# A change to a kernel

A Trainium2 kernel in Tile. Each change is traced through the code before it is run; then its result is given, and at the end why.

## The inputs

From the reference program:

~~~python
D_MODEL = 1024
BATCH = 1
SEQ = 512
DEPTH = 1
CHUNK = 64
EPS = 1e-6
RWKV_HEAD = 64
RWKV_HEADS = 8
RWKV_WIDTH = RWKV_HEADS * RWKV_HEAD
DECAY_LORA = 64
ICLR_LORA = 64
GATE_LORA = 128
GN_EPS = 64e-5
MLSTM_HEADS = 4
MLSTM_DK = 64
MLSTM_DV = 128
MLSTM_QK = MLSTM_HEADS * MLSTM_DK
MLSTM_WIDTH = MLSTM_HEADS * MLSTM_DV
CONV_WIDTH = 4
GATE_SOFTCAP = 15.0
MIX_WIDTH = RWKV_WIDTH + MLSTM_WIDTH
RWKV_COLS = 3 * RWKV_WIDTH + DECAY_LORA + ICLR_LORA + GATE_LORA
MLSTM_COLS = 2 * MLSTM_QK + 2 * MLSTM_WIDTH + 2 * MLSTM_HEADS
IN_COLS = RWKV_COLS + MLSTM_COLS
N_GROUPS = 4
EXPERTS_PER_GROUP = 8
N_EXPERTS = N_GROUPS * EXPERTS_PER_GROUP
TOP_K = 2
D_EXPERT = 256
D_CONV = D_MODEL
CONV_WIDTH_2 = 31
SSM_EXPAND = 2
D_INNER = SSM_EXPAND * D_MODEL
HEAD_DIM = 64
N_SSM_HEADS = D_INNER // HEAD_DIM
D_STATE = 128
SSM_CONV_WIDTH = 4
D_XBC = D_INNER + 2 * N_GROUPS * D_STATE
D_FF = ((8 * D_MODEL // 3 + 255) // 256) * 256
NORM_EPS = 1e-6
LN_EPS = 1e-5
def setup_inputs(seed=0):
    out = dict(first_inputs(seed))
    for name, value in second_inputs(seed + 1).items():
        if name != "x":
            out[name + "_2"] = value
    return out
def setup_inputs(seed=0):
    import zlib
    import numpy as np
    out = dict(_drawn_inputs(seed))
    spreads = {}
    factors = {'ada_b': 4.462,
     'mix_norm_w': 7.935,
     'rwkv_w_up': 22.04,
     'rwkv_k_k': 200.0,
     'rwkv_k_a': 4.494,
     'rwkv_gn_w': 64.0,
     'rwkv_gn_b': 200.0,
     'mlstm_conv_b': 200.0,
     'mlstm_i_b': 64.0,
     'mlstm_hn_w': 64.0,
     'ffn_norm_w': 31.816,
     'moe_b_group': 64.0,
     'moe_b_router': 64.0,
     'b_ada_mix_2': 5.571,
     'conv_dw_b_2': 8.0,
     'conv_ln_w_2': 3.976,
     'conv_ln_b_2': 35.732,
     'ssm_conv_b_2': 8.0,
     'd_skip_2': 8.0,
     'ssm_norm_w_2': 3.068,
     'b_ada_ffn_2': 4.781,
     'rwkv_w0': 8.0,
     'mlstm_conv_w': 8.0,
     'mlstm_f_b': 8.0}
    for name, (base, spread) in spreads.items():
        noise = np.random.default_rng([zlib.crc32(name.encode()), seed]).standard_normal(out[name].shape)
        drawn = base * np.exp(spread * noise) if base else spread * noise
        out[name] = __import__('jax').numpy.asarray(drawn.astype(out[name].dtype))
    for name, factor in factors.items():
        out[name] = (out[name] * factor).astype(out[name].dtype)
    return out
~~~

## The kernel

This version passes the check below. Parts that the changes do not touch are left out, as marked.

~~~python
import math
from contextlib import ExitStack, contextmanager
import concourse.bass as bass
import concourse.tile as tile
from concourse import mybir
from concourse._compat import with_exitstack
F32 = mybir.dt.float32
F32R = mybir.dt.float32r
I32 = mybir.dt.int32
AF = mybir.ActivationFunctionType
ALU = mybir.AluOpType
AX = mybir.AxisListType
PSUM = bass.MemoryType.PSUM
DRAM = bass.MemoryType.DRAM
NK = 8
NT = 4
DECAY = math.exp(-0.5)
class Kern:
    def __init__(self, ctx, tc, a):
        self.ctx, self.tc, self.nc, self.a = ctx, tc, tc.nc, a
        self.pc = self.pg = ctx.enter_context(tc.tile_pool(name="const", bufs=1))
        self.pw = ctx.enter_context(tc.tile_pool(name="weights", bufs=1))
        self.pb = None
        self.nb = {}
        self.ps = ctx.enter_context(tc.tile_pool(name="psum", bufs=1, space=PSUM))
        self.pd = ctx.enter_context(tc.tile_pool(name="dram", bufs=1, space=DRAM))
        self.cols, self.rows = {}, {}
        self.bg, self.credit = {}, {}
        self.uid = 0
        self.consts()
    @contextmanager
    def stage(self, name, **nb):
        with self.tc.tile_pool(name=name, bufs=1, reuse_waits="tile") as pool:
            self.pb = self.pc = pool
            self.nb = nb
            yield
    LATER = (600, 0)
    @contextmanager
    def right(self, name):
        with self.tc.tile_pool(name=name, bufs=1, side="right", reuse_waits="tile") as pool:
            yield pool
    def later(self, gen, q=0):
        self.bg.setdefault(q, []).append(gen)
# ... lines 44 to 56 left out
    def drain(self, q=0):
        while self.bg.get(q):
            self.pump(1, q)
    def u(self, shape=(128, 512), dt=F32, name="u"):
        return self.pb.tile(list(shape), dt, name=name, tag="u2", bufs=self.nb["u2"])
    def v4(self, shape, dt=F32, name="v"):
        return self.pb.tile(list(shape), dt, name=name, tag="v4", bufs=self.nb["v4"])
    def half(self, shape, dt=F32, name="half"):
        return self.pr.tile(list(shape), dt, name=name, tag="h8", bufs=1)
    def r(self, shape, dt=F32, name="r", bufs=1):
        return self.pb.tile(list(shape), dt, name=name, tag="r_" + name, bufs=bufs)
    def big(self, shape=(128, 8, 512), dt=F32, name="big"):
        return self.pg.tile(list(shape), dt, name=name, tag="big", bufs=2)
    def keep(self, shape, dt=F32, name="keep"):
        self.uid += 1
        return self.pg.tile(list(shape), dt, name="%s_%d" % (name, self.uid))
    def mm(self, shape=(128, 512), name="mm"):
        return self.ps.tile(list(shape), F32, name=name, tag="mm", bufs=3)
    def pt(self, shape=(128, 512), name="pt"):
        return self.ps.tile(list(shape), F32, name=name, tag="pt", bufs=5)
    def spill(self, t):
        d = self.pd.tile([128, 512], F32, name="spill%d" % self.uid)
        self.uid += 1
        self.nc.gpsimd.dma_start(d, t)
        return d
    def fetch(self, d):
        t = self.u(name="fetch")
        self.nc.gpsimd.dma_start(t, d)
        return t
    def consts(self):
        nc, pc = self.nc, self.pc
        g = nc.gpsimd
        self.ones = pc.tile([128, 128], F32, name="ones")
        g.memset(self.ones, 1.0)
        self.ident = pc.tile([128, 128], F32, name="ident")
        g.affine_select(self.ident, self.ones, pattern=[[1, 128]], base=0, channel_multiplier=-1,
                        compare_op=ALU.is_equal, fill=0.0)
        self.eps = pc.tile([128, 1], F32, name="eps")
        g.memset(self.eps, 1e-6)
        self.mhalf = pc.tile([128, 16], F32, name="mhalf")
        g.memset(self.mhalf, -0.5)
    def sheet(self, items, pool, q=None):
        nc = self.nc
        cur, at, groups = None, 0, []
# ... lines 101 to 113 left out
        for t, rows, parts in groups:
# ... lines 115 to 117 left out
            c = pool.tile([128, rows], F32, name="cols%d" % self.uid)
# ... lines 119 to 124 left out
    DEEP = dict(wraw=8, whi=5, wlo=5)
    def wload(self, w, n0, width, k0=0, nk=NK, deep=False):
        m = nk * width
        if deep:
            get = lambda t, dt: self.pm.tile([128, 1024], dt, name="m" + t, tag="m" + t, bufs=self.DEEP[t])
        else:
            get = lambda t, dt: self.pw.tile([128, 1024], dt, name=t, tag=t, bufs=3 if t == "wraw" else 2)
        raw = get("wraw", F32)
        src = w[k0 * 128:(k0 + nk) * 128, n0:n0 + width].rearrange("(k p) n -> p k n", p=128)
        self.loaded = self.nc.sync.dma_start(raw[:, :m].rearrange("p (k n) -> p k n", n=width), src).ins
        return raw, get, m, width
    def wcut(self, block):
        raw, get, m, width = block
        hi, lo = get("whi", F32R), get("wlo", F32R)
        self.nc.scalar.activation(hi[:, :m], raw[:, :m], AF.Copy)
        self.nc.vector.tensor_tensor(lo[:, :m], raw[:, :m], hi[:, :m].bitcast(F32), op=ALU.subtract)
        return tuple(t[:, :m].rearrange("p (k n) -> p k n", n=width) for t in (hi, lo))
    def wblock(self, *args, **kw):
        return self.wcut(self.wload(*args, **kw))
    def wraw(self, src, nk):
        raw = self.pw.tile([128, 1024], F32, name="wraw", tag="wraw", bufs=3)
        r = raw.rearrange("p (k n) -> p k n", k=nk)
        self.nc.sync.dma_start(r, src)
        return r
    def split(self, hi, lo, src):
        self.nc.scalar.activation(hi, src, AF.Copy)
        self.nc.vector.tensor_tensor(lo, src, hi.bitcast(F32), op=ALU.subtract)
    def mm3(self, out, lh, ll, rh, rl, start=True, stop=True):
        t = self.nc.tensor
        t.matmul(out, lh, rh, start=start, stop=False)
        t.matmul(out, lh, rl, start=False, stop=False)
        t.matmul(out, ll, rh, start=False, stop=stop)
    def proj_f(self, out, w, m0, mw, x, nk=NK):
        for k in range(nk):
            self.mm3(out, w[0][:, k, m0:m0 + mw], w[1][:, k, m0:m0 + mw], x[0][:, k], x[1][:, k],
                     start=(k == 0), stop=(k == nk - 1))
    def silu_c(self, name):
        t = self.keep([128, 8], name="silu")
        self.nc.scalar.activation(t, self.cols[name], AF.Silu)
        return t
    def ada_acc(self, cs, w, n0, width=1024):
        nc = self.nc
        V = nc.vector
        acc = self.v4([128, 1024], name="acc") if width == 1024 else self.u(name="acc")
# ... lines 169 to 186 left out
        for acc in self.ada_acc(cs, w, n0 + k0 * 128, kn * 128):
# ... lines 188 to 196 left out
    def ada_row(self, cs, w, n0, b, name, scale_by=None):
        nc = self.nc
        for acc in self.ada_acc(cs, w, n0):
            yield
        dst = self.pd.tile([1, 1024], F32, name="row_" + name)
# ... lines 202 to 216 left out
    def row(self, name):
        r = self.v4([128, 1024], name="row")
        self.nc.gpsimd.dma_start(r, self.rows[name].to_broadcast([128, 1024]))
        return r
    def rstd(self, xs):
        nc = self.nc
        st = self.pb.tile([128, 4], F32, name="rstd", tag="stat", bufs=8)
        for j in range(2):
            junk = self.u(name="junk")
            nc.scalar.activation(junk, xs[j], AF.Square, accum_out=st[:, j:j + 1])
        nc.vector.tensor_tensor(st[:, 2:3], st[:, 0:1], st[:, 1:2], op=ALU.add)
        nc.vector.tensor_scalar(st[:, 2:3], st[:, 2:3], 1.0 / 1024, 1e-6, op0=ALU.mult, op1=ALU.add)
        nc.gpsimd.tensor_tensor(st[:, 3:4], st[:, 2:3], self.mhalf[:, 0:1], op=ALU.pow)
        return st[:, 3:4]
    def to_features(self, xs):
        out = []
        for k in range(NK):
# ... lines 234 to 257 left out
    def spread(self, col4):
        p = self.pt(name="spread")
        for t in range(NT):
            self.nc.tensor.matmul(p[:, t * 128:(t + 1) * 128], col4[:, t:t + 1].to_broadcast([128, 128]), self.ident,
                                  start=True, stop=True)
        return p
    def residual(self, xsrc, w, y, gate, dst=None, nk=NK, features=True, dstT=None, logits=None, mul=None, back=False,
                 each=None):
        nc = self.nc
        Te = nc.tensor
# ... lines 268 to 270 left out
        for j in range(4):
# ... lines 272 to 274 left out
            for n, k0 in enumerate(reversed(ks) if back else ks):
                kn = min(4, nk - k0)
                hi, lo = self.wblock(w, c0, 256, k0, kn)
                for t in range(NT):
                    s = slice(t * 128, (t + 1) * 128)
                    for k in range(kn):
                        xh, xl = y[0][k0 + k][:, s], y[1][k0 + k][:, s]
                        first = n == 0 and k == 0 and t % 2 == 0
                        last = n == len(ks) - 1 and k == kn - 1
                        o = ps[t // 2][:, t % 2]
                        Te.matmul(o, xh, hi[:, k], start=first, stop=False, skip_group_check=True)
                        Te.matmul(o, xl, hi[:, k], start=False, stop=False, skip_group_check=True)
                        Te.matmul(o, xh, lo[:, k], start=False, stop=last, skip_group_check=True)
                self.pump(2)
                if each is not None:
                    each()
            g = gate[:, None, c0:c0 + 256].to_broadcast([128, 2, 256])
            row = []
            for i in range(2):
                x = self.u([128, 2, 256], name="xres")
                nc.sync.dma_start(x, view(xsrc, 2 * i, c0))
                y_ = self.u([128, 2, 256], name="gy")
                nc.vector.tensor_tensor(y_, ps[i], g, op=ALU.mult)
                nc.vector.tensor_tensor(x, x, y_, op=ALU.add)
                for t in range(2):
                    nc.scalar.activation(y_[:, t], x[:, t], AF.Square, accum_out=ss[:, j, 2 * i + t:2 * i + t + 1])
                if dst is not None:
                    nc.gpsimd.dma_start(view(dst, 2 * i, c0), x)
                row.append(x)
            pieces.append(row)
            for k in range(2 * j, 2 * j + 2):
# ... lines 306 to 312 left out
                if k % 2:
                    nc.vector.tensor_copy(h, p)
                else:
                    nc.scalar.activation(h, p, AF.Copy)
                xT.append(h)
                if dstT is not None:
                    nc.gpsimd.dma_start(dstT[k], h)
                if logits is not None:
                    pl, wl = logits
                    for t in range(NT):
                        Te.matmul(pl[:, t], h[:, t * 128:(t + 1) * 128], wl[:, k], start=(k == 0 and t == 0),
                                  stop=(k == 7), skip_group_check=True)
            if mul is not None:
                for x in row:
                    nc.vector.tensor_tensor(x, x, mul[:, None, c0:c0 + 256].to_broadcast([128, 2, 256]), op=ALU.mult)
# ... lines 328 to 331 left out
    def log1pexp(self, out, z, sign):
        V, A = self.nc.vector, self.nc.scalar
        sh = [128, z.shape[1], z.shape[2]]
        t = lambda nm: self.pb.tile(sh, F32, name=nm, tag=nm, bufs=1)
# ... lines 336 to 338 left out
        V.tensor_scalar(w, e, 2.0, None, op0=ALU.add)
        V.reciprocal(w, w)
        V.tensor_tensor(w, w, e, op=ALU.mult)
        V.tensor_tensor(w2, w, w, op=ALU.mult)
        cs = [2.0 / (2 * k + 1) for k in range(9)]
        V.tensor_scalar(p, w2, cs[8], cs[7], op0=ALU.mult, op1=ALU.add)
# ... lines 345 to 347 left out
        V.tensor_tensor(p, p, w, op=ALU.mult)
        if sign > 0:
            V.scalar_tensor_tensor(out, z, 0.0, p, op0=ALU.max, op1=ALU.add)
        else:
            V.scalar_tensor_tensor(out, z, 0.0, p, op0=ALU.min, op1=ALU.subtract)
def vec(ap):
    return ap.rearrange("o (r c) -> (o r) c", c=128)
def taps(ap):
    return ap.rearrange("o j (r c) -> (o j r) c", c=128)
class RWKV:
    HEADS = (slice(0, 64), slice(64, 128))
    PACE = 1
    def __init__(self, K, h, w_in):
        self.K, self.h, self.w = K, h, w_in
        nc, pc = K.nc, K.pr
        g = nc.gpsimd
        P = lambda n, w=128: pc.tile([128, w], F32, name=n)
# ... lines 365 to 390 left out
        self.pcs = pc.tile([128, 4, 8], F32, name="rw_pc")
        self.lora = [K.u(name="lora") for _ in range(2)]
        for j, n in enumerate(("rwkv_w_up", "rwkv_a_up")):
            g.memset(self.lora[j], 0.0)
            nc.sync.dma_start(self.lora[j][j * 64:j * 64 + 64], K.a[n][0])
    def shifted(self, i, name, out=None):
        K, nc = self.K, self.K.nc
        wb = K.wblock(self.w, i * 128, 128)
        p = K.mm(name="pin")
        K.proj_f(p, wb, 0, 128, self.h)
        u = K.u([128, 8, 64], name=name) if out is None else out
        p3 = p.rearrange("p (c t) -> p c t", t=64)
        mu = K.cols["mu"][:, i:i + 1]
# ... lines 404 to 408 left out
    def project(self):
        K, nc = self.K, self.K.nc
        V, A, Te = nc.vector, nc.scalar, nc.tensor
# ... lines 412 to 439 left out
        for p in range(4):
            c1 = lambda n: K.cols[n][:, p:p + 1]
            q5 = K.pr.tile([128, 8, 5, 64], F32, name="q5", tag="q5", bufs=4)
# ... lines 443 to 445 left out
            L = sg[p]
            V.tensor_tensor_scan(L, self.rst, L, 0.0, op0=ALU.mult, op1=ALU.add)
            Pt = K.pr.tile([128, 8, 65], F32, name="P", tag="Ppad", bufs=2)
# ... lines 449 to 463 left out
            V.scalar_tensor_tensor(k2, flat(ur), c1("r_k"), k2, op0=ALU.mult, op1=ALU.mult)
            pb = K.pt(name="pbon")
            Te.matmul(pb, self.mhead, k2, start=True, stop=True)
            self.shifted(8 + p, "uv", out=q5[:, :, 4])
            bv = K.u(name="bv")
            V.tensor_tensor(c3(bv), c3(pb), q5[:, :, 4], op=ALU.mult)
            self.q5.append(q5)
            self.bv.append(K.spill(bv))
    def pair(self, out, lhsT, rhs, start=True, stop=True):
        for s in self.HEADS:
            self.K.nc.tensor.matmul(out[s], lhsT[s], rhs[s], start=start, stop=stop)
    def solve(self):
        K, nc = self.K, self.K.nc
        V, A_, g = nc.vector, nc.scalar, nc.gpsimd
# ... lines 478 to 487 left out
        A = K.v4([128, 32, 32], name="Amat")
        T = self.T = K.v4([128, 32, 32], name="Tmat")
        tmp = K.v4([128, 32, 32], name="Ttmp")
        qs = self.qs = [(slice(q * 32, q * 32 + 32), slice((q % 2) * 32, (q % 2) * 32 + 32)) for q in range(4)]
        for q, f in qs:
# ... lines 493 to 502 left out
    def join(self):
        K, nc = self.K, self.K.nc
        V, g = nc.vector, nc.gpsimd
        AT, T, qs = self.AT, self.T, self.qs
        DD = K.big([128, 2, 32, 64], name="DD")
# ... lines 508 to 517 left out
        for p in range(4):
# ... lines 519 to 522 left out
            X = K.u([128, 8, 64], name="X")
# ... lines 524 to 531 left out
    def scan(self):
        K, nc = self.K, self.K.nc
        V, A, Te, g = nc.vector, nc.scalar, nc.tensor, nc.gpsimd
        tile = lambda n, w=128, b=4: K.pr.tile([128, w], F32, name=n, tag="rw_" + n, bufs=b)
        self.Y = [K.u(name="yr") for _ in range(4)]
        NX = 4
        x4s, bts = [], []
        for i in range(NX):
            x4 = K.u([128, 4, 128], name="x4")
            bt = K.pr.tile([128, 128], F32, name="rw_bt%d" % i)
# ... lines 542 to 549 left out
        def prep(n):
# ... lines 551 to 565 left out
            MT = tile("MT", 128, 5)
# ... lines 567 to 571 left out
        def first(n):
            c, p = divmod(n, 4)
            s1, MT, al, BT = units[n][:4]
            q1 = K.mm([128, 512], name="pq1")
            o = q1[:, 0:128]
            Te.matmul(o, BT, s1[:, 256:384], start=True, stop=(c == 0))
            if c:
                Te.matmul(o, al, St[p], start=False, stop=True)
            R1 = tile("R1")
            A.activation(R1, o, AF.Copy)
            units[n][4:6] = [q1, R1]
        def second(n):
            c, p = divmod(n, 4)
            q1, R1 = units[n][4:6]
            o = q1[:, 128:256]
            Te.matmul(o, self.TT[:, p * 8 + c], R1, start=True, stop=True)
            SA = tile("SA")
            A.activation(SA, o, AF.Copy, scale=-1.0)
            units[n][6] = SA
        def third(n):
# ... lines 592 to 603 left out
            if c < 7:
                Sn = tile("St", 128, 6)
                pcc = self.pcs[:, p, c:c + 1]
                if c:
                    StP = tile("StP", 128, 3)
                    A.activation(StP, St[p], AF.Copy, scale=pcc)
                    V.scalar_tensor_tensor(Sn, o, pcc, StP, op0=ALU.mult, op1=ALU.add)
                else:
                    V.tensor_scalar(Sn, o, pcc, None, op0=ALU.mult)
                St[p] = Sn
# ... lines 614 to 631 left out
        for _ in self.finish(1):
            pass
    def finish(self, half):
        K, nc = self.K, self.K.nc
        V, A, Te = nc.vector, nc.scalar, nc.tensor
# ... lines 637 to 672 left out
class MLSTM:
    def __init__(self, K, h, w_in):
        self.K, self.h, self.w = K, h, w_in
        nc, pc, g = K.nc, K.pc, K.nc.gpsimd
        self.pick = pc.tile([128, 4, 4], F32, name="ml_pick")
# ... lines 678 to 680 left out
        self.neg = pc.tile([128, 128], F32, name="ml_neg")
# ... lines 682 to 684 left out
        self.gb = pc.tile([128, 8], F32, name="ml_gb")
        for j, n in enumerate(("mlstm_i_b", "mlstm_f_b")):
            nc.sync.dma_start(self.gb[:, j * 4:j * 4 + 4], K.a[n].to_broadcast([128, 4]))
    def proj(self, c0, width=128):
        K = self.K
        wb = K.wblock(self.w, 1792 + c0, width)
        p = K.mm(name="pin")
        K.proj_f(p[0:width], wb, 0, width, self.h)
        K.pump(3, 1)
        return p
    def project(self):
        K, nc = self.K, self.K.nc
        V, A, Te = nc.vector, nc.scalar, nc.tensor
# ... lines 698 to 700 left out
        gt = K.pc.tile([128, 4, 8], F32, name="gt")
# ... lines 702 to 706 left out
        V.tensor_scalar(gt, gt, 15.0, None, op0=ALU.mult)
# ... lines 708 to 718 left out
        for i in range(4):
            p = self.proj(i * 128)
            acc = K.u(name="qk")
            w = lambda j: K.cols["cw"][:, j * 4 + i:j * 4 + i + 1]
            A.activation(acc, p, AF.Identity, scale=w(3), bias=K.cols["cb"][:, i:i + 1])
            for j in range(3):
                d = 3 - j
                V.scalar_tensor_tensor(acc[:, d:], p[:, 0:512 - d], w(j), acc[:, d:], op0=ALU.mult, op1=ALU.add)
            A.activation(acc, acc, AF.Silu)
            self.qk.append(acc)
        self.v = [K.u(name="mv") for _ in range(4)]
        for j in range(2):
# ... lines 731 to 750 left out
    def decays(self):
        K, nc = self.K, self.K.nc
        V, Te = nc.vector, nc.tensor
# ... lines 754 to 757 left out
        V.tensor_tensor_scan(m, lf, li, 0.0, op0=ALU.add, op1=ALU.max)
# ... lines 759 to 768 left out
        colb = K.pc.tile([128, 4, 4], F32, name="ml_colb")
        V.tensor_copy(colb, pcb)
        self.m, self.rows, self.colb = m, rows, colb
    def mix(self, Y):
        K, nc = self.K, self.K.nc
        V, A, Te = nc.vector, nc.scalar, nc.tensor
# ... lines 775 to 808 left out
        V.tensor_tensor(em, ms, em, op=ALU.max)
# ... lines 810 to 819 left out
        rs = K.pc.tile([128, 2, 16], F32, name="ml_rs")
# ... lines 821 to 831 left out
def first_mixer(K):
    nc, a = K.nc, K.a
    V, A, Te = nc.vector, nc.scalar, nc.tensor
    K.sheet([("c", vec(a["c"])), ("c2", vec(a["c_2"])), ("ada_b", vec(a["ada_b"])), ("nw", vec(a["mix_norm_w"]))], K.pg, nc.sync)
    cs, cs2 = K.silu_c("c"), K.silu_c("c2")
    K.cs2 = cs2
# ... lines 838 to 840 left out
    for n0, b, name, by in sections:
        K.later(K.ada_cols(cs, ada_w, n0, b, name, by, part=0))
    K.drain()
    xs = []
    for t in range(NT):
        xs.append([K.u(name="x") for _ in range(2)])
        for j in range(2):
            nc.sync.dma_start(xs[t][j], a["x"][0, t * 128:(t + 1) * 128, j * 512:(j + 1) * 512])
    for t in range(NT):
        r = K.rstd(xs[t])
        for x in xs[t]:
            V.tensor_scalar(x, x, r, None, op0=ALU.mult)
    xT = K.to_features(xs)
    for n0, b, name, by in sections:
        K.later(K.ada_cols(cs, ada_w, n0, b, name, by, part=1))
# ... lines 856 to 870 left out
    K.later(K.ada_row(cs, ada_w, 3072, row(3), "shift_f"))
    K.later(K.ada_cols(cs, ada_w, 5120, part(5), "gate_f"))
    K.later(K.ada_cols(cs2, w2, 1024, K.cols["b2"][:, 8:16], "scale_m2", K.cols["nw2"]))
    K.later(K.ada_cols(cs2, w2, 0, K.cols["b2"][:, 0:8], "shift_m2"))
    K.later(K.ada_row(cs2, w2, 2048, a["b_ada_mix_2"][0:1, 2048:3072], "gate_m2"))
    with K.right("rwkv") as K.pr:
# ... lines 877 to 883 left out
        Y = {}
# ... lines 885 to 896 left out
    x1 = [K.pd.tile([128, 512], F32, name="x1_%d" % k) for k in range(NK)]
    moe = MoE(K, x1)
    K.pm = K.late.enter_context(K.right("moe_weights"))
    moe.router()
    gate = K.row("gate_m")
    pl = K.pt([128, 4, 36], name="plog")
    scr, shr = K.row("scale_f"), K.row("shift_f")
    pieces, rstd, _ = K.residual(a["x"][0], a["w_out"][0], (his, los), gate, dstT=x1, logits=(pl, moe.wr), mul=scr,
                                 back=True, each=moe.prefetch)
    moe.prefetch_rest()
    moe.take(pieces, rstd, pl, shr)
    return moe
class MoE:
    CAP = 64
    def __init__(self, K, x1):
        self.K, self.x1 = K, x1
        self.ahead = []
    def router(self):
        K, nc, a = self.K, self.K.nc, self.K.a
        V, G, Te = nc.vector, nc.gpsimd, nc.tensor
# ... lines 917 to 922 left out
        self.before = K.pc.tile([128, 128], F32, name="before")
        G.affine_select(self.before, K.ones, pattern=[[1, 128]], base=0, channel_multiplier=-1,
                        compare_op=ALU.is_gt, fill=0.0)
        K.sheet([("scale_f", vec(K.rows["scale_f"])), ("shift_f", vec(K.rows["shift_f"]))], K.pc)
        self.wr = wr = K.u([128, 8, 36], name="wr")
        for w, s, n in (("moe_w_group", 0, 4), ("moe_w_router", 4, 32)):
            nc.sync.dma_start(wr[:, :, s:s + n], a[w][0].rearrange("(k p) n -> p k n", p=128))
        br = K.pc.tile([128, 36], F32, name="br")
        nc.sync.dma_start(br[:, 0:4], a["moe_b_group"].to_broadcast([128, 4]))
        nc.sync.dma_start(br[:, 4:36], a["moe_b_router"].to_broadcast([128, 32]))
        p = K.pt([128, 36], name="plc")
        for k in range(8):
            Te.matmul(p, K.cols["shift_f"][:, k:k + 1].to_broadcast([128, 128]), wr[:, k], start=(k == 0), stop=(k == 7))
        self.lc = K.pc.tile([128, 36], F32, name="lconst")
        V.tensor_tensor(self.lc, p, br, op=ALU.add)
        V.tensor_tensor(wr, wr, K.cols["scale_f"][:, :, None].to_broadcast([128, 8, 36]), op=ALU.mult)
    def first_max(self, vals, n, name):
        K, V = self.K, self.K.nc.vector
# ... lines 941 to 944 left out
        V.tensor_tensor(eq, vals, mx.to_broadcast(sh), op=ALU.is_equal)
        rev = self.rev[:, None, 32 - n:].to_broadcast(sh)
        V.tensor_tensor(eq, eq, rev, op=ALU.mult)
# ... lines 948 to 950 left out
        V.tensor_tensor(oh, rev, t.to_broadcast(sh), op=ALU.is_equal)
        return oh, mx
    def take(self, pieces, rstd, pl, shr):
        K, nc = self.K, self.K.nc
        V, A, G, Te = nc.vector, nc.scalar, nc.gpsimd, nc.tensor
# ... lines 956 to 958 left out
        M = self.route(lg)
# ... lines 960 to 976 left out
    def route(self, lg):
        K, nc = self.K, self.K.nc
        V, A, Te = nc.vector, nc.scalar, nc.tensor
# ... lines 980 to 990 left out
        O = []
# ... lines 992 to 995 left out
        M = K.r([128, 4, 32], name="M")
        V.tensor_tensor(M, O[0], O[1], op=ALU.add)
        self.later = (gl, gm, m1, m2, O)
        return M
    def rank(self, M):
        K, nc = self.K, self.K.nc
        V, Te = nc.vector, nc.tensor
        pr = K.pt([128, 5, 32], name="prank")
        flat = lambda x: x.rearrange("p t e -> p (t e)")
        Te.matmul(flat(pr[:, 0:4]), self.before, flat(M), start=True, stop=False, skip_group_check=True)
        for n in range(3, -1, -1):
            Te.matmul(flat(pr[:, 4 - n:5]), K.ones, flat(M[:, 0:n + 1]), start=False, stop=(n == 0),
                      skip_group_check=True)
        self.rm = K.keep([128, 4, 32], name="rankm")
        V.scalar_tensor_tensor(self.rm, pr[:, 0:4], 1.0, M, op0=ALU.add, op1=ALU.mult)
        self.pr = pr
    def weigh(self):
        K, nc = self.K, self.K.nc
        V, A = nc.vector, nc.scalar
# ... lines 1015 to 1023 left out
        V.tensor_tensor(ex, gl, gm.to_broadcast([128, 4, 4]), op=ALU.subtract)
# ... lines 1025 to 1030 left out
        V.tensor_tensor(e, m2, m1, op=ALU.subtract)
        A.activation(e, e, AF.Exp)
        w1 = K.r([128, 4, 1], name="w1")
        V.tensor_scalar(w1, e, 1.0, None, op0=ALU.add)
# ... lines 1035 to 1038 left out
        V.tensor_scalar(fits, rank, float(self.CAP), None, op0=ALU.is_lt)
        slot = K.r([128, 4, 32], name="slot")
        V.tensor_tensor(slot, rank, self.e64[:, None, :].to_broadcast([128, 4, 32]), op=ALU.add)
        V.tensor_tensor(slot, slot, fits, op=ALU.mult)
# ... lines 1043 to 1046 left out
        for j in range(2):
# ... lines 1048 to 1055 left out
            if j == 0:
                V.tensor_copy(self.over, q2)
            else:
                V.tensor_tensor(self.over, self.over, q2, op=ALU.add)
            V.tensor_tensor(q, O[j], fits, op=ALU.mult)
# ... lines 1061 to 1063 left out
    def onehot(self, g):
        K = self.K
        oh = K.pm.tile([128, 4, 4, 64], F32R, name="oh", tag="oh", bufs=1)
        K.nc.vector.tensor_tensor(oh, self.io[:, None, None, :].to_broadcast([128, 4, 4, 64]),
                                  self.rm[:, :, 4 * g:4 * g + 4, None].to_broadcast([128, 4, 4, 64]), op=ALU.is_equal)
        return oh
    def gather(self, g):
        K, nc = self.K, self.K.nc
        V, A, Te = nc.vector, nc.scalar, nc.tensor
        oh = self.oh
        xs = K.pb.tile([128, 8, 4, 2, 64], F32R, name="xs", tag="xs", bufs=2)
        for part, src in enumerate((self.hhi, self.hlo)):
            for k2 in range(4):
                p = K.pt([128, 2, 4, 64], name="pxs")
                for i in range(2):
                    k = k2 * 2 + i
                    for t in range(NT):
                        Te.matmul(p[:, i], src[:, t, k * 128:(k + 1) * 128], oh[:, t],
                                  start=(t == 0), stop=(t == NT - 1))
                A.activation(xs[:, k2 * 2:k2 * 2 + 2, :, part], p, AF.Copy)
                if part == 1 and k2 == 3 and g < 7:
                    self.oh = self.onehot(g + 1)
                yield xs
    def blocks(self):
        wg, wu, wd = (self.K.a[n][0] for n in ("moe_w_gate", "moe_w_up", "moe_w_down"))
        for e in range(32):
            for w in (wg, wu):
                for kh in range(2):
                    yield w[e], 0, 256, kh * 4, 4
            for j in range(2):
                yield wd[e], j * 512, 512, 0, 2
    FIRST = "DDDDDSSDDD"
    def load(self):
        if self.n == 0:
            self.todo = self.blocks()
        deep = self.FIRST[self.n] == "D" if self.n < len(self.FIRST) else self.n % 3 != 1
        self.n += 1
        self.ahead.append(self.K.wload(*next(self.todo), deep=deep))
    def prefetch(self):
        self.seen += 1
        if self.seen > self.START and self.n < 5:
            with self.K.tc.issue_after(self.K.loaded):
                self.load()
            self.ahead[-1] = self.K.wcut(self.ahead[-1])
    START = 6
    n, seen = 0, 0
    def prefetch_rest(self):
        while self.n < len(self.FIRST):
            with self.K.tc.issue_after(self.K.loaded):
                self.load()
            if self.n in (6, 7):
                self.ahead[-1] = self.K.wcut(self.ahead[-1])
    def block(self):
        if not self.ahead:
            self.load()
        b = self.ahead.pop(0)
        return b if len(b) == 2 else self.K.wcut(b)
    def experts(self):
        K, nc, a = self.K, self.K.nc, self.K.a
        V, A, G, Te = nc.vector, nc.scalar, nc.gpsimd, nc.tensor
        wg, wu, wd = (a[n][0] for n in ("moe_w_gate", "moe_w_up", "moe_w_down"))
        self.ys = K.pd.tile([2048, 1024], F32, name="ys")
        ii = K.pc.tile([128, 64], F32, name="ii64")
        V.tensor_copy(ii[0:64], K.ident[0:64, 0:64])
        V.tensor_copy(ii[64:128], K.ident[64:128, 64:128])
        block = self.block
        nxt = self.gather(0)
        for xs in nxt:
            pass
        self.overflow()
        tail = None
        for e in range(32):
            if e % 4 == 0 and e:
                for xs in nxt:
                    pass
            if e % 4 == 0 and e < 28:
                nxt = self.gather(e // 4 + 1)
            cur, e4 = xs if e % 4 == 0 else cur, e % 4
            gu = K.u(name="gu")
            pg = K.mm([128, 2, 256], name="pgu")
            for j, w in enumerate((wg, wu)):
                for kh in range(2):
                    hi, lo = block()
                    for k in range(4):
                        x = cur[:, kh * 4 + k, e4].rearrange("p a b -> p (a b)")
# ... lines 1149 to 1151 left out
            if e < 28:
                for _ in range(2):
                    xs = next(nxt)
            if tail is not None:
                tail()
            ph = K.pt([128, 4, 64], name="ph")
# ... lines 1158 to 1162 left out
            ah = K.pb.tile([128, 2, 64], F32R, name="ah", tag="ah", bufs=3)
            al = K.pb.tile([128, 2, 64], F32R, name="al", tag="al", bufs=3)
            K.split(ah, al, sl)
            wds = [block() for j in range(2)]
            def tail(e=e, ah=ah, al=al, wds=wds):
                yo = K.v4([64, 1024], name="yo")
                for j in range(2):
                    pd = K.mm([64, 512], name="pdn")
                    hi, lo = wds[j]
                    for f in range(2):
                        K.mm3(pd, ah[:, f], al[:, f], hi[:, f], lo[:, f], start=(f == 0), stop=(f == 1))
                    (V.tensor_copy if j else lambda o, i: A.activation(o, i, AF.Copy))(yo[:, j * 512:(j + 1) * 512], pd)
                nc.gpsimd.dma_start(self.ys[e * 64:(e + 1) * 64, :], yo)
            if e == 28:
                self.x = K.pb.tile([128, 8, 512], F32, name="x1T", tag="xs", bufs=2)
                for k in range(8):
                    nc.sync.dma_start(self.x[:, k], self.x1[k])
        tail()
    def overflow(self):
        K, nc, a = self.K, self.K.nc, self.K.a
        V, A, Te = nc.vector, nc.scalar, nc.tensor
        wg, wu, wd = (a[n][0] for n in ("moe_w_gate", "moe_w_up", "moe_w_down"))
        most = nc.values_load(self.most[0:1, 0:1], min_val=0, max_val=512)
        with K.tc.If(most > self.CAP):
            hT = K.pb.tile([128, 8, 512], F32, name="ohT", tag="xs", bufs=2)
            acc = [K.v4([128, 2, 512], name="oacc") for _ in range(4)]
            for t in range(4):
                nc.gpsimd.memset(acc[t], 0.0)
                for j in range(2):
                    c = slice(j * 512, (j + 1) * 512)
                    h = K.u(name="oh")
                    V.tensor_tensor(h, self.hhi[:, t, c].bitcast(F32), self.hlo[:, t, c].bitcast(F32), op=ALU.add)
                    p = K.pt(name="poh")
                    for k in range(4):
                        Te.transpose(p[:, k * 128:(k + 1) * 128], h[:, k * 128:(k + 1) * 128], K.ident)
                    for k in range(4):
                        V.tensor_copy(hT[:, j * 4 + k, t * 128:(t + 1) * 128], p[:, k * 128:(k + 1) * 128])
            for e in range(32):
                act = []
                R = K.spread(self.over[:, :, e])
                for f in range(2):
                    ps = []
                    for w in (wg, wu):
                        wr = K.wraw(w[e][:, f * 128:(f + 1) * 128].rearrange("(k p) n -> p k n", p=128), 8)
                        p = K.mm(name="pov")
                        for k in range(8):
                            Te.matmul(p, wr[:, k], hT[:, k], start=(k == 0), stop=(k == 7))
                        ps.append(p)
                    s = K.u(name="oact")
                    A.activation(s, ps[0], AF.Silu)
                    V.tensor_tensor(s, s, ps[1], op=ALU.mult)
                    V.tensor_tensor(s, s, R, op=ALU.mult)
                    act.append(s)
                for j in range(2):
                    wr = K.wraw(wd[e][:, j * 512:(j + 1) * 512].rearrange("(k p) n -> p k n", p=128), 2)
                    for i in range(4):
                        p = K.mm(name="pov")
                        for f in range(2):
                            Te.matmul(p, wr[:, f, i * 128:(i + 1) * 128], act[f], start=(f == 0), stop=(f == 1))
                        d = acc[2 * j + i // 2][:, i % 2]
                        V.tensor_tensor(d, d, p, op=ALU.add)
            for k in range(8):
                x = K.u(name="ox")
                nc.sync.dma_start(x, self.x1[k])
                V.scalar_tensor_tensor(x, acc[k // 2][:, k % 2], K.cols["gate_f"][:, k:k + 1], x,
                                       op0=ALU.mult, op1=ALU.add)
                nc.sync.dma_start(self.x1[k], x)
    def combine(self, x3):
        K, nc = self.K, self.K.nc
        V, A, G, Te = nc.vector, nc.scalar, nc.gpsimd, nc.tensor
        fin, gate = K.cols["fin"], K.cols["gate_f"]
        sums = K.pc.tile([128, 8, 2], F32, name="sums")
        G.memset(sums, 1.0)
        V.tensor_tensor(sums[:, :, 1], fin, fin, op=ALU.mult)
        x = self.x
        ys = []
        for t in range(NT):
            for j in range(2):
                y = K.pm.tile([128, 1024], F32, name="yg", tag="mwraw", bufs=K.DEEP["wraw"])
# ... lines 1242 to 1245 left out
        def add_up(t, sq):
            for k in range(8):
                Te.matmul(prow[:, t * 128:(t + 1) * 128], sums[:, k], sq[:, k], start=(k == 0), stop=(k == 7))
        sq = None
        for t in range(NT):
# ... lines 1251 to 1254 left out
            for h in range(2):
# ... lines 1256 to 1258 left out
                for k in range(h * 4, h * 4 + 4):
                    V.scalar_tensor_tensor(x[:, k, c], p[:, k % 4], gate[:, k:k + 1], x[:, k, c],
                                           op0=ALU.mult, op1=ALU.add)
            if t:
                add_up(t - 1, sq)
            sq = K.v4([128, 8, 128], name="sq")
            A.activation(sq, x[:, :, c], AF.Square)
        add_up(3, sq)
# ... lines 1267 to 1273 left out
        st = K.pc.tile([128, 3, 4], F32, name="moe_st")
# ... lines 1275 to 1290 left out
def first_moe(K, moe):
    moe.experts()
    x3 = K.pd.tile([512, 1024], F32, name="x3")
    return x3, moe.combine(x3)
class Mixer2:
    def __init__(self, K, xsrc, h):
        self.K, self.x, self.h = K, xsrc, h
# ... lines 1298 to 1304 left out
        self.tri = pc.tile([128, 128], F32, name="tri")
        g.affine_select(self.tri, K.ones, pattern=[[1, 128]], base=0, channel_multiplier=-1,
                        compare_op=ALU.is_ge, fill=0.0)
        self.mean = pc.tile([128, 128], F32, name="mean1024")
        g.memset(self.mean, 1.0 / 1024)
        self.dtb = pc.tile([128, 32], F32, name="dtb")
        nc.gpsimd.dma_start(self.dtb, a["dt_bias_2"].to_broadcast([128, 32]))
        self.am = pc.tile([128, 32], F32, name="am")
        nc.gpsimd.dma_start(self.am, a["a_log_2"].to_broadcast([128, 32]))
        nc.scalar.activation(self.am, self.am, AF.Exp)
        self.dsk = pc.tile([128, 16], F32, name="dsk")
# ... lines 1316 to 1318 left out
        self.rg = pc.tile([128, 5, 8], F32, name="rg")
    def proj(self, c0, width=128):
        K = self.K
        wb = K.wblock(self.w, c0, width)
        p = K.mm(name="pin")
        K.proj_f(p[0:width], wb, 0, width, self.h)
        return p
    def conv_in(self):
        K, nc = self.K, self.K.nc
        self.uc = []
        K.later(self.conv31())
        for i in range(8):
            sg = K.u(name="sgb")
            nc.scalar.activation(sg, self.proj(1024 + i * 128), AF.Sigmoid)
            K.pump(self.PACE[5] if i else 0)
            pa = self.proj(i * 128)
            u = K.pb.tile([128, 542], F32, name="uc", tag="uc", bufs=8)
# ... lines 1336 to 1341 left out
    def conv31(self):
        K, nc = self.K, self.K.nc
        V, A = nc.vector, nc.scalar
# ... lines 1345 to 1360 left out
    def col_sums(self, x):
        p = self.K.pt([128, 4], name="pms")
        for c in range(4):
            self.K.nc.tensor.matmul(p[:, c:c + 1], x[:, c * 128:(c + 1) * 128], self.K.ones[:, 0:1], start=True, stop=True)
        return p
    def rsqrt4(self, r, p, n, eps):
        V, G = self.K.nc.vector, self.K.nc.gpsimd
        V.tensor_scalar(r[:, 0:4], p, 1.0 / n, eps, op0=ALU.mult, op1=ALU.add)
        G.tensor_tensor(r[:, 4:8], r[:, 0:4], self.K.mhalf[:, 0:4], op=ALU.pow)
        return r[:, 4:8]
    def conv_norm(self):
        K, nc = self.K, self.K.nc
        V, A, Te = nc.vector, nc.scalar, nc.tensor
        self.his, self.los = [], []
        pm = K.pt(name="pmean")
        Te.matmul(pm, self.mean, self.sum, start=True, stop=True)
        ss = self.sum
        for i in range(8):
            V.tensor_tensor(self.co[i], self.co[i], pm, op=ALU.subtract)
            if i == 0:
                A.activation(ss, self.co[0], AF.Square)
            else:
                sq = K.u(name="sq")
                A.activation(sq, self.co[i], AF.Square)
# ... lines 1385 to 1398 left out
    def conv_out(self):
        K, nc = self.K, self.K.nc
        V, A = nc.vector, nc.scalar
        gs = []
        for i in range(8):
# ... lines 1404 to 1407 left out
            gs.append(sg)
        while len(self.his) < 8:
            K.pump()
        for sg in gs:
# ... lines 1412 to 1427 left out
    def conv4(self, i):
        K, nc = self.K, self.K.nc
        V, A = nc.vector, nc.scalar
        p = self.proj(4096 + i * 128)
        c = K.u(name="xbc")
        w = lambda j: K.cols["sw"][:, j * 24 + i:j * 24 + i + 1]
        A.activation(c, p, AF.Identity, scale=w(3), bias=K.cols["sb"][:, i:i + 1])
        for j in range(3):
            d = 3 - j
            V.scalar_tensor_tensor(c[:, d:], p[:, 0:512 - d], w(j), c[:, d:], op0=ALU.mult, op1=ALU.add)
        return c
    def group_in(self, g):
        K = self.K
# ... lines 1441 to 1455 left out
    def steps(self):
        K, nc = self.K, self.K.nc
        V, A, Te = nc.vector, nc.scalar, nc.tensor
# ... lines 1459 to 1467 left out
        sm = lambda n: K.pc.tile([128, 4, 32], F32, name=n)
        self.dt, da, self.acs, self.wd, self.et = sm("ss_dt"), sm("ss_da"), sm("ss_acs"), sm("ss_wd"), sm("ss_et")
        V.tensor_tensor(self.dt, pT, self.dtb[:, None, :].to_broadcast([128, 4, 32]), op=ALU.add)
        K.log1pexp(self.dt, self.dt, sign=1.0)
# ... lines 1472 to 1489 left out
        self.acd = K.pd.tile([32, 512], F32, name="acs_rows")
        nc.gpsimd.dma_start(self.acd, af)
        yield
    def ssd(self, g, tiles):
        K, nc = self.K, self.K.nc
        V, A, Te = nc.vector, nc.scalar, nc.tensor
        B, C, X, Z = tiles[0], tiles[1], tiles[2:6], tiles[6:10]
# ... lines 1497 to 1511 left out
        def decays(i):
            h0 = 8 * g + 2 * i
            E = K.v4([128, 2, 4, 128], name="E")
# ... lines 1515 to 1542 left out
        for c in range(3):
# ... lines 1544 to 1548 left out
            if c == 0:
                A.activation(sn, p, AF.Copy)
            else:
                V.tensor_tensor(h8(sn), h8(st[c]), bc(self.et, c), op=ALU.mult)
                V.tensor_tensor(sn, sn, p, op=ALU.add)
            st.append(sn)
        yield
        for i in range(4):
# ... lines 1557 to 1574 left out
            if i == 0:
                ss = K.u(name="gsum")
                A.activation(ss, y, AF.Square)
            else:
                A.activation(z, y, AF.Square)
                V.tensor_tensor(ss, ss, z, op=ALU.add)
# ... lines 1581 to 1589 left out
        K, nc, a = self.K, self.K.nc, self.K.a
        V, A, Te = nc.vector, nc.scalar, nc.tensor
# ... lines 1592 to 1617 left out
    PACE = (0.9, 0.5, 1.1, 1.0, 1.0, 1.2)
def second_mixer(K, x3, h):
    a = K.a
    m = Mixer2(K, x3, h)
    x4 = K.pd.tile([512, 1024], F32, name="x4")
# ... lines 1623 to 1636 left out
    K.drain()
    gate = K.row("gate_m2")
    _, rstd, xT = K.residual(x3, a["w_out_2"][0], (mh, ml), gate, x4)
    return x4, K.modulate(xT, K.spread(rstd), K.cols["scale_f2"], K.cols["shift_f2"])
def second_ffn(K, x4, h, dst):
    a, nc = K.a, K.nc
    V, A = nc.vector, nc.scalar
    gate = K.row("gate_f2")
    fnw = K.v4([128, 1024], name="fnw2")
    nc.gpsimd.dma_start(fnw, a["final_norm_w_2"][None, :].to_broadcast([128, 1024]))
    wi = a["w_ffn_in_2"][0]
    his, los = [], []
    for i in range(22):
# ... lines 1650 to 1657 left out
        V.tensor_tensor(s, s, ps[1], op=ALU.mult)
# ... lines 1659 to 1661 left out
        los.append(lo)
    pieces, rstd, _ = K.residual(x4, a["w_ffn_down_2"][0], (his, los), gate, None, nk=22, features=False)
    for j in range(4):
        c = slice(j * 256, (j + 1) * 256)
        for i in range(2):
            x = pieces[j][i]
            for t in range(2):
                n = 2 * i + t
                V.scalar_tensor_tensor(x[:, t], x[:, t], rstd[:, n:n + 1], fnw[:, c], op0=ALU.mult, op1=ALU.mult)
            nc.sync.dma_start(dst[i * 256:(i + 1) * 256, c].rearrange("(t p) c -> p t c", p=128), x)
@with_exitstack
def kernel_body(ctx: ExitStack, tc: tile.TileContext, a, out):
    K = Kern(ctx, tc, a)
    with ExitStack() as K.late:
        with K.stage("mix1", u2=19, v4=5):
            moe = first_mixer(K)
        with K.stage("moe", u2=5, v4=4):
            x3, h = first_moe(K, moe)
    with K.stage("mix2", u2=50, v4=4):
        x4, h = second_mixer(K, x3, h)
    with K.stage("ffn", u2=58, v4=2):
        second_ffn(K, x4, h, out)
_INS = [
# ... lines 1685 to 1693 left out
_OUTS = [((1, 512, 1024), "float32")]
def kernel(**inputs):
# ... lines 1696 to 1702 left out
    for name in _INS:
        a = _np.ascontiguousarray(inputs[name])
        arrays[f"in_{name}_dram"] = a
        args[name] = nc.dram_tensor(f"in_{name}_dram", a.shape, _mybir.dt.from_np(a.dtype),
                                    kind="ExternalInput").ap()
    shape, dtype = _OUTS[0]
    out = nc.dram_tensor("out_0_dram", shape, _mybir.dt.from_np(_np.dtype(dtype)), kind="ExternalOutput").ap()
# ... lines 1710 to 1714 left out
~~~

## The check

Each version is built for the chip and then run in the instruction-level simulator with its race detector on. The run must end, and the outputs must be finite and agree with the reference within bounds. A version can fail by a data race, a semaphore race, a deadlock, NaN or inf, wrong values, a read of memory that it has not written, or a refusal by the build. The simulator fills memory that was never written with NaN and refuses most reads of bytes that still belong to an earlier tile. Tile gives a tile its slot at its first write; tiles of one tag take their slots in the order in which the code first writes them, while other ready work may be reordered; a deadlock over slots is found when the kernel is built. The race detector takes semaphore waits and drains, with what follows from them, as order. Queue order serves between TensorE's matmuls and transposes, except in the row-tile case below; on another engine it does not order a compute instruction's write after an earlier compute instruction's read, whatever the distance. It also counts as data races, when nothing orders them, two engines on one PSUM bank and 32-partition quadrant, reads included; two matmuls from different row tiles of one tiling mode into one bank and quadrant; and two Pool instructions in which different Q7 cores both read or both write the same 16 partitions, the cores being counted from each operand's start partition. A wait on an engine's compute instruction covers its earlier compute instructions. Most reads of SBUF or PSUM bytes last written under another tensor's name are refused, padding included.

## Change 1, to the kernel above

~~~diff
--- before.py
+++ after.py
@@ -1092,11 +1092,12 @@
                     yield w[e], 0, 256, kh * 4, 4
             for j in range(2):
                 yield wd[e], j * 512, 512, 0, 2
-    FIRST = "DDDDDSSDDD"
-    def load(self):
+    FIRST = "DDDDDSS" + "DDDDDDDD" + "SSS"
+    def load(self, deep=None):
         if self.n == 0:
             self.todo = self.blocks()
-        deep = self.FIRST[self.n] == "D" if self.n < len(self.FIRST) else self.n % 3 != 1
+        if deep is None:
+            deep = self.FIRST[self.n] == "D" if self.n < len(self.FIRST) else self.n % 3 != 1
         self.n += 1
         self.ahead.append(self.K.wload(*next(self.todo), deep=deep))
     def prefetch(self):
@@ -1130,9 +1131,12 @@
         nxt = self.gather(0)
         for xs in nxt:
             pass
-        self.overflow()
         tail = None
         for e in range(32):
+            if e == 30:
+                while len(self.ahead) < 6:
+                    self.load(True)
+                self.overflow()
             if e % 4 == 0 and e:
                 for xs in nxt:
                     pass
@@ -1182,12 +1186,11 @@
         K, nc, a = self.K, self.K.nc, self.K.a
         V, A, Te = nc.vector, nc.scalar, nc.tensor
         wg, wu, wd = (a[n][0] for n in ("moe_w_gate", "moe_w_up", "moe_w_down"))
+        gate = K.cols["gate_f"]
         most = nc.values_load(self.most[0:1, 0:1], min_val=0, max_val=512)
         with K.tc.If(most > self.CAP):
-            hT = K.pb.tile([128, 8, 512], F32, name="ohT", tag="xs", bufs=2)
-            acc = [K.v4([128, 2, 512], name="oacc") for _ in range(4)]
+            hT = [K.v4([128, 2, 512], name="ohT") for _ in range(4)]
             for t in range(4):
-                nc.gpsimd.memset(acc[t], 0.0)
                 for j in range(2):
                     c = slice(j * 512, (j + 1) * 512)
                     h = K.u(name="oh")
@@ -1196,7 +1199,7 @@
                     for k in range(4):
                         Te.transpose(p[:, k * 128:(k + 1) * 128], h[:, k * 128:(k + 1) * 128], K.ident)
                     for k in range(4):
-                        V.tensor_copy(hT[:, j * 4 + k, t * 128:(t + 1) * 128], p[:, k * 128:(k + 1) * 128])
+                        V.tensor_copy(hT[2 * j + k // 2][:, k % 2, t * 128:(t + 1) * 128], p[:, k * 128:(k + 1) * 128])
             for e in range(32):
                 act = []
                 R = K.spread(self.over[:, :, e])
@@ -1206,7 +1209,7 @@
                         wr = K.wraw(w[e][:, f * 128:(f + 1) * 128].rearrange("(k p) n -> p k n", p=128), 8)
                         p = K.mm(name="pov")
                         for k in range(8):
-                            Te.matmul(p, wr[:, k], hT[:, k], start=(k == 0), stop=(k == 7))
+                            Te.matmul(p, wr[:, k], hT[k // 2][:, k % 2], start=(k == 0), stop=(k == 7))
                         ps.append(p)
                     s = K.u(name="oact")
                     A.activation(s, ps[0], AF.Silu)
@@ -1216,17 +1219,11 @@
                 for j in range(2):
                     wr = K.wraw(wd[e][:, j * 512:(j + 1) * 512].rearrange("(k p) n -> p k n", p=128), 2)
                     for i in range(4):
+                        k = j * 4 + i
                         p = K.mm(name="pov")
                         for f in range(2):
                             Te.matmul(p, wr[:, f, i * 128:(i + 1) * 128], act[f], start=(f == 0), stop=(f == 1))
-                        d = acc[2 * j + i // 2][:, i % 2]
-                        V.tensor_tensor(d, d, p, op=ALU.add)
-            for k in range(8):
-                x = K.u(name="ox")
-                nc.sync.dma_start(x, self.x1[k])
-                V.scalar_tensor_tensor(x, acc[k // 2][:, k % 2], K.cols["gate_f"][:, k:k + 1], x,
-                                       op0=ALU.mult, op1=ALU.add)
-                nc.sync.dma_start(self.x1[k], x)
+                        V.scalar_tensor_tensor(self.x[:, k], p, gate[:, k:k + 1], self.x[:, k], op0=ALU.mult, op1=ALU.add)
     def combine(self, x3):
         K, nc = self.K, self.K.nc
         V, A, G, Te = nc.vector, nc.scalar, nc.gpsimd, nc.tensor
~~~

### Trace

1. The hunks, in order.
- Hunk 1: `FIRST` grows from 10 to 18 letters, `"DDDDDSS" + "DDDDDDDD" + "SSS"`, and `load` gains a `deep` argument. It touches the tags `mwraw` (8 slots), `mwhi`/`mwlo` (5 each), `wraw` (3) and `whi`/`wlo` (2 each).
- Hunk 2: `overflow()` moves from before the expert loop to `e == 30`, preceded by deep loads until `ahead` holds 6 blocks.
- Hunk 3: `gate` is read outside the `If`; `hT` becomes four `v4` tiles `[128, 2, 512]`; `acc` and its memsets go.
- Hunks 4 and 5: `hT[k]` is re-indexed as `hT[k // 2][:, k % 2]`.
- Hunk 6: each down-projection result is added into `self.x` directly; the round trip through `self.x1` in DRAM goes.

2. The prefetch with the longer `FIRST`. `residual` runs 4 values of `j` with 2 blocks each, assuming `ks` steps by 4 over `nk=8` (`ks` is left out), so `each()` runs 8 times. With `START = 6`, trips 7 and 8 load and cut blocks 0 and 1. `prefetch_rest` then loads blocks 2 to 17. `self.n` is incremented before the test `self.n in (6, 7)`, so blocks 5 and 6 (both S) are cut at once.
- Uncut deep raws: blocks 2, 3, 4 and 7 to 14, which is 11 tiles on 8 `mwraw` slots.
- Blocks 0 and 1 free their raw slots after the cut. Blocks 2, 3, 4, 7, 8, 9, 10, 11 fill the eight slots.
- Block 12 must wait for block 2's cut, made by `block()` in expert 0; blocks 13 and 14 wait for the cuts of 3 and 4.

Do those cuts depend on anything behind block 12 on the sync queue? The cut of block 2 needs raw 2 (loaded earlier), an `mwhi` slot (2 of 5 taken) and the scalar and vector engines. `gather(0)` needs `hhi`, `hlo` and `oh`; `take` is partly left out, and its printed engine list is `V, A, G, Te`. `rstd` comes from the left-out tail of `residual`. The printed lines show no sync DMA that expert 0 needs behind block 12. One open point: these waiting loads are traced inside stage `mix1`, while their releasing readers are traced inside stage `moe`. The tiles come from `pw` and `pm`, which both outlive the stage change (`pm` sits on `K.late`).

3. Shallow blocks 15, 16, 17 take the three `wraw` slots, freed by the cuts of 5 and 6 and of the residual's last block. Blocks 5 and 6 hold both `whi` slots. Block 5 is expert 0's second `wd` block, read in `tail` during e=1; block 6 is expert 1's first block. Block 15 is cut in e=2 (blocks 12 to 17), by which time both readers have been written. Blocks 15, 16 and 17 are three shallow cuts in a row on 2 slots. Block 15 is read by the `pgu` matmuls of e=2, so 16 takes a free slot. Block 17 waits for 15's matmuls, which precede it in the code. Block 19 (19 % 3 = 1, shallow, e=3's second block) then needs a `whi` slot while 16 and 17 hold both. Their readers are `tail` of e=2, which is called in e=3 only after the `for j, w` loop: `if tail is not None: tail()`.

4. Is that a cycle? The cut of block 19 waits for the release of `whi` of block 16. That release needs the `pdn` matmuls of tail(e=2), written after e=3's `pgu` matmuls that read block 19. Dependencies of tail(2): `ah`/`al` of e=2, blocks 16 and 17, a `v4` slot for `yo`, and an `mm` slot for `pd`. `pg` of e=3 takes one of 3 `mm` slots at its first write, the matmul on block 18, which is deep and available. `pd` is first written after `pg` in code order, so it can follow block 18's first matmul with a second slot. The scheduler may reorder ready work, so tail(2)'s matmuls can be placed before the matmuls on block 19. `pd` for j=0 is evacuated by `A.activation`, which is ready while the blocked cut is not. The j=1 `pd` takes the third slot. The suspicion closes: tail(2) needs nothing from block 19, and no tag order puts its tiles behind block 19's `whi`.

5. The loads at `e == 30`. `ahead` is empty by then, since `block()` loads one at a time after block 17, and `n` = 180. Six deep loads (180 to 185) take 6 of 8 `mwraw` slots, uncut. They are traced before the `If` and read after it. Block 186 onward follows `n % 3` as before, and `blocks()` yields 192 in all.

6. Slots inside the `If`, which is scheduled as one unit, with tail(29) still unwritten at that point.
- `v4` (4 slots): `hT` needs all four. `yo` of tail(28) was written in e=29 and is released by its gpsimd DMA, before the `If`. `yo` of tail(29) comes after the `If`. `M` and the routing tiles use `r_` tags. `gate`, `scr` and `shr` belong to the `mix1` pool. The passing version also held four `v4` tiles there (`acc`), and the count is 4 of 4 with no holder across the block.
- `wraw` (3): shallow raws up to 178 were cut in e=29, so all three are free.
- `mm` (3): `pg` of e=29 is read by the left-out lines before `K.split`; the `If` holds at most `ps[0]`, `ps[1]` and one more.
- `u2` (5): `act` holds 2; `gu` of e=29 is consumed within e=29, in left-out lines.
- `pt` (5): `R` and `poh`; gathers end at e=27.
- `whi`, `mwhi` held for tail(29) are not requested inside the `If`.

7. `self.x`: who writes it first? At `e == 28`, `nc.sync.dma_start(self.x[:, k], self.x1[k])` fills all 8 planes. Its `xs` slot is gather(6)'s, free after e=27; gather(7) holds the other. The `If` at e=30 updates it in place, with one PSUM input and a pointer scalar from SBUF, all starting at partition 0, which is legal for the vector engine. With `k = j * 4 + i`, `wr[:, f, i*128:...]` covers output features `j*512 + i*128`, which is plane k. Summing `gate * p` per expert equals the old `gate * acc` up to rounding. If the branch is skipped, `self.x` holds `x1` as before.

8. `hT` indices: plane `j*4 + k` maps to tile `2j + k//2`, half `k % 2`. For j=1, k=3 that is tile 3, half 1, which the reader names as `7 // 2`, `7 % 2`. All 512 columns are written over t=0..3 before the first read. `hhi`, `hlo`, `over` and `most` are read later than before; their allocation is left out. The removed DRAM round trip ordered only `x1` writes before the e=28 loads, and `x1` now has just the residual's writers.

9. Weighing. No printed line gives a race, a stale read or a wrong index. The riskiest places are slot waits: 11 uncut raws on 8 slots across the stage change, and blocks 16, 17 and 19 on two `whi` slots, which closes because tail(2) depends on nothing of block 19. A build-time deadlock from step 2 remains the main alternative. The forecast is a pass.

Verdict before the run: it passes the check (chance of passing: 57 in 100).

### Result

The version passed the check.

## Why change 1 passed

A near version deadlocked:

~~~text
DeadlockException: Deadlock detected!
Tile wraw_8304 (needed by I-8206, BassTileConditionalBlock from kernel.py::1190) is waiting for a slot of tag 'wraw' (without tag= or offset=, a tile's tag is its name) of pool 'weights' (bufs=3); only 1 of that tag's slots is held (by wraw_8188), but this control-flow block can't start until as many are free as its body uses.
Tile whi_11356 (needed by I-11358, InstActivation from kernel.py::139) is waiting for a slot of tag 'whi' (without tag= or offset=, a tile's tag is its name) of pool 'weights' (bufs=2); all of that tag's slots are held by whi_11289, whi_8170.
[cut]
~~~

From that version to this one:

~~~diff
--- before.py
+++ after.py
@@ -1094,8 +1094,9 @@
                 yield wd[e], j * 512, 512, 0, 2
     FIRST = "DDDDDSS" + "DDDDDDDD" + "SSS"
-    def load(self):
+    def load(self, deep=None):
         if self.n == 0:
             self.todo = self.blocks()
-        deep = self.FIRST[self.n] == "D" if self.n < len(self.FIRST) else self.n % 3 != 1
+        if deep is None:
+            deep = self.FIRST[self.n] == "D" if self.n < len(self.FIRST) else self.n % 3 != 1
         self.n += 1
         self.ahead.append(self.K.wload(*next(self.todo), deep=deep))
@@ -1135,5 +1136,5 @@
             if e == 30:
                 while len(self.ahead) < 6:
-                    self.load()
+                    self.load(True)
                 self.overflow()
             if e % 4 == 0 and e:
~~~

The weak place is the `wraw` tag (`bufs=3`), which the `If` in `overflow` uses through `K.wraw`. The deciding rule comes from the message: the block "can't start until as many are free as its body uses". With one slot of three held, it did not start.

In the near version `self.load()` runs at `n` = 180 to 185 and follows `self.n % 3 != 1`, so blocks 181 and 184 are shallow. They are loaded before the `If` and cut after it. The message does not name blocks. Likely `whi_8170` is block 178, kept for expert 29's `tail`; `whi_11289` is block 181, already cut; and `wraw_8188` is block 184, whose cut waits for `whi_11356`. The readers of both held `whi` tiles likely write `mm` tiles that follow the `If`'s in tag order. The `If` waits for the raw slot, the cut for a `whi` slot, and that slot for the `If`.

`self.load(True)` puts all six blocks on `mwraw`, 6 of 8 slots, a tag the `If` never requests. The last earlier shallow raw, 178, is cut in expert 29. In the original kernel the shallow blocks 5 and 6 were cut at once, so no `wraw` tile waited across `overflow()`. On the chip: not run.

The trace in hindsight. Steps 5 and 6 decided it: six deep loads on `mwraw`, and `wraw` free once block 178 is cut. Step 9 misjudged the ranking: it named the prefetch and blocks 16, 17 and 19, and never asked what `self.load(True)` prevents. Step 2 rested on left-out lines (`ks`, `take`, the end of `residual`), step 6 on those for `pg` and `gu`, step 8 on unseen allocations, and step 4 on the scheduler moving `tail` ahead. The build settles the slot doubts of steps 2 and 4. No output shows that `most > self.CAP` held, so the values of steps 7 and 8 may be not run.

To carry over. When a change moves a `tc.If` block into a prefetching loop, list the tags its body allocates and check that the tiles of those tags written before the block and released only by code that depends on it leave as many slots free as the body uses. Work out by index which prefetched blocks land on which tag.
